# A change to a kernel

A Trainium2 kernel in Tile for eight cores. Each change is traced through the code before it is run; then its result is given, and at the end why.

## The inputs

From the reference program:

~~~python
D_MODEL = 1024
BATCH = 1
SEQ = 512
DEPTH = 2
N_MEM = 256
GROUP_WIDTH = 512
D_MIX = 4 * GROUP_WIDTH
NORM_EPS = 1e-6
RET_HEADS = 4
RET_HEAD_DIM = 128
RET_CHUNK = 128
ROPE_BASE = 10000.0
SSD_HEADS = 8
SSD_HEAD_DIM = 64
SSD_GROUPS = 2
SSD_STATE = 128
SSD_CONV = 4
SSD_CHUNK = 128
SSD_BC = SSD_GROUPS * SSD_STATE
SSD_CONV_DIM = GROUP_WIDTH + 2 * SSD_BC
SSD_NORM_GROUP = GROUP_WIDTH // SSD_GROUPS
DT_MIN = 1e-3
DT_MAX = 1e-1
A_INIT_MIN = 1.0
A_INIT_MAX = 16.0
SB_HEADS = 4
SB_HEAD_DIM = 128
SB_BLOCK = 128
MEM_HEADS = 4
MEM_HEAD_DIM = 128
IN_SIZES = (GROUP_WIDTH, GROUP_WIDTH, GROUP_WIDTH, GROUP_WIDTH,
            SSD_CONV_DIM, GROUP_WIDTH, SSD_HEADS,
            GROUP_WIDTH, GROUP_WIDTH, GROUP_WIDTH, GROUP_WIDTH,
            GROUP_WIDTH, GROUP_WIDTH)
D_IN = sum(IN_SIZES)
kernel_name = 'hymba_style_ret_ssd_stickbreak_mem'
_drawn_inputs = setup_float32
def setup_float32(seed: int = 0) -> dict:
    key = jax.random.key(0)
    ks = jax.random.split(key, 14)
    f32 = jnp.float32
    def gain(k, shape):
        return 1.0 + 0.02 * jax.random.normal(k, shape, f32)
    dt0 = jnp.exp(jax.random.uniform(ks[7], (DEPTH, SSD_HEADS), f32, math.log(DT_MIN), math.log(DT_MAX)))
    return {
        'x': jax.random.normal(ks[0], (BATCH, SEQ, D_MODEL), f32),
        'mem': jax.random.normal(ks[1], (BATCH, N_MEM, D_MODEL), f32),
        'pre_norm_g': gain(ks[2], (DEPTH, D_MODEL)),
        'post_norm_g': gain(ks[3], (DEPTH, D_MODEL)),
        'w_in': jax.random.normal(ks[4], (DEPTH, D_MODEL, D_IN), f32) * D_MODEL ** -0.5,
        'conv_w': jax.random.normal(ks[5], (DEPTH, SSD_CONV, SSD_CONV_DIM), f32) * SSD_CONV ** -0.5,
        'conv_b': 0.02 * jax.random.normal(ks[6], (DEPTH, SSD_CONV_DIM), f32),
        'dt_bias': dt0 + jnp.log(-jnp.expm1(-dt0)),
        'a_log': jnp.log(jax.random.uniform(ks[8], (DEPTH, SSD_HEADS), f32, A_INIT_MIN, A_INIT_MAX)),
        'd_skip': gain(ks[9], (DEPTH, SSD_HEADS)),
        'ssd_norm_g': gain(ks[10], (DEPTH, GROUP_WIDTH)),
        'mem_norm_g': gain(ks[11], (DEPTH, D_MODEL)),
        'w_mem_kv': jax.random.normal(ks[12], (DEPTH, D_MODEL, 2 * GROUP_WIDTH), f32) * D_MODEL ** -0.5,
        'w_out': jax.random.normal(ks[13], (DEPTH, D_MIX, D_MODEL), f32) * D_MIX ** -0.5,
    }
def setup_float32(seed=0):
    import zlib
    import numpy as np
    out = dict(_drawn_inputs(seed))
    spreads = {}
    factors = {'post_norm_g': 2.747, 'd_skip': 5.026, 'ssd_norm_g': 3.499, 'mem_norm_g': 8.0}
    for name, (base, spread) in spreads.items():
        noise = np.random.default_rng([zlib.crc32(name.encode()), seed]).standard_normal(out[name].shape)
        drawn = base * np.exp(spread * noise) if base else spread * noise
        out[name] = jnp.asarray(drawn.astype(out[name].dtype))
    for name, factor in factors.items():
        out[name] = (out[name] * factor).astype(out[name].dtype)
    return out
def setup_inputs():
    return {k: jnp.asarray(v).astype(jnp.bfloat16) for k, v in setup_float32(0).items()}
~~~

## The kernel

This version passes the check below.

~~~python
import math
import numpy as np
import ml_dtypes
import concourse.bass as bass
from concourse import mybir
from contextlib import ExitStack
F32 = mybir.dt.float32
BF = mybir.dt.bfloat16
ACT = mybir.ActivationFunctionType
ALU = mybir.AluOpType
AX = mybir.AxisListType
ENG = mybir.EngineType
GROUPS = [list(range(8))]
NEG = -1.0e30
EPS = 1e-6
SCALE = 128 ** -0.5
OFS = [0, 512, 896, 1152]
def input_shard_spec():
    return {"x": (None, ("core_a", "core_b"), None)}
def _tables():
    bf = ml_dtypes.bfloat16
    d = 128
    inv = 10000.0 ** (-np.arange(0, d, 2, dtype=np.float64) / d)
    t = np.arange(512, dtype=np.float64)
    ang = t[:, None] * inv[None, :]
    cos = np.concatenate([np.cos(ang), np.cos(ang)], 1).T
    sin = np.concatenate([np.sin(ang), np.sin(ang)], 1).T
    g = 1.0 - 2.0 ** (-5.0 - np.arange(4))
    tab = np.zeros((4, 128, 4, 512))
    for h in range(4):
        dk = g[h] ** (256 - t) * SCALE
        dq = g[h] ** (t - 256)
        tab[h, :, 0], tab[h, :, 1] = cos * dk, sin * dk
        tab[h, :, 2], tab[h, :, 3] = cos * dq, sin * dq
    p = np.arange(128)
    rot = np.zeros((128, 128))
    rot[p[64:], p[64:] - 64] = -1.0
    rot[p[:64], p[:64] + 64] = 1.0
    k_, m_ = p[:, None], p[None, :]
    consts = np.stack([
        np.eye(128),
        rot,
        np.where(k_ > m_, -1.0, 0.0),
        -np.ones((128, 128)),
        np.full((128, 128), 1.0 / 128),
        np.where(k_ <= m_, 0.0, NEG),
        np.ones((128, 128)),
        np.where(k_ < m_, 0.0, NEG),
        np.where(k_ <= m_, 1.0, 0.0),
    ], 1)
    cf = np.stack([np.eye(128), np.ones((128, 128))], 1)
    pc = np.zeros((8, 2))
    pc[:4] = (1.0, 1.0 / 128)
    pc[4:] = (SCALE, 0.0)
    return tab.astype(bf), consts.astype(bf), cf.astype(np.float32), pc.astype(np.float32)
def kernel(tc, ins, outs):
    nc = tc.nc
    V, S, G, PE = nc.vector, nc.scalar, nc.gpsimd, nc.tensor
    out = outs[0]
    pid = nc.partition_id()
    half = pid % 2
    pair = pid // 2
    grp = pid // 4
    hd = pid % 4
    tab_n, consts_n, cf_n, pc_n = _tables()
    tab_d = nc.inline_tensor(tab_n, "ropetab")
    consts_d = nc.inline_tensor(consts_n, "constsb")
    cf_d = nc.inline_tensor(cf_n, "constsf")
    pc_d = nc.inline_tensor(pc_n, "percore")
    es = ExitStack()
    cp = es.enter_context(tc.sbuf_pool(name="const", bufs=1))
    wp = es.enter_context(tc.sbuf_pool(name="wts", bufs=1))
    ap = es.enter_context(tc.sbuf_pool(name="act", bufs=1))
    pj = es.enter_context(tc.psum_pool(name="pj", bufs=3))
    ps = es.enter_context(tc.psum_pool(name="ps", bufs=5))
    def pjt(shape, dt=F32):
        return pj.tile(shape, dt, tag="pj", name="pj")
    def pst(shape, dt=F32):
        return ps.tile(shape, dt, tag="ps", name="ps")
    def st(shape, dt, tag, bufs=1):
        return ap.tile(shape, dt, tag=tag, name=tag, bufs=bufs)
    def mm(o, l, r, start=True, stop=True):
        PE.matmul(o, l, r, start=start, stop=stop, skip_group_check=True)
    def act(o, i, f, **kw):
        return S.activation(o, i, f, **kw)
    flight = []
    depth = 3
    def dma(o, i):
        d = nc.sync.dma_start(out=o, in_=i)
        if len(flight) >= depth:
            tc.add_manual_dep(d.ins, flight[-depth].ins.name,
                              mybir.DependencyInfo(mybir.DependencyClass.Sync, mybir.DependencyReason.DATA),
                              reason="bounded prefetch")
        flight.append(d)
        return d
    xf = cp.tile([128, 1024], BF, name="xf")
    nc.sync.dma_start(out=xf[:], in_=ins["x"][0])
    cb = cp.tile([128, 9, 128], BF, name="cb")
    ident, rot, ntri, nones, o128, cmask, ones, smask, kmask = (cb[:, i, :] for i in range(9))
    vec = cp.tile([64, 128], BF, name="vec")
    V.memset(vec[32:64, :], 0.0)
    nc.sync.dma_start(out=vec[0:16, :], in_=ins["pre_norm_g"].rearrange("l (k p) -> (l k) p", p=128))
    WID = dict(z=72, u=128, g=128, gm=128, k=128, q=128, qm=128, v=128, mkv=256)
    W = []
    for l in range(2):
        w = {nm: wp.tile([128, 8, wd], BF, name=f"w_{nm}{l}") for nm, wd in WID.items()}
        w["out"] = [wp.tile([128, 4, 512], BF, name=f"w_o{i}{l}") for i in range(4)]
        W.append(w)
    hcol = grp * 3592 + hd * 128
    def ld(dst, l, col, n):
        dma(dst, ins["w_in"][l][:, bass.ds(col, n)].rearrange("(k p) c -> p k c", p=128))
    def load_zu(l):
        w = W[l]
        ld(w["z"][:, :, 0:64], l, pid * 64 + 3072, 64)
        dma(w["z"][:, :, 64:72], ins["w_in"][l][:, 3584:3592].rearrange("(k p) c -> p k c", p=128))
        ld(w["u"][:, :, 0:64], l, pid * 64 + 2048, 64)
        ld(w["u"][:, :, 64:128], l, pid * 64 + 2560, 64)
    def load_in(l):
        w = W[l]
        ld(w["g"][:], l, hcol + 1536, 128)
        ld(w["gm"][:], l, pair * 128 + 6152, 128)
        if l == 0:
            load_mkv(0)
        ld(w["k"][:], l, hcol + 512, 128)
        if l == 0:
            dma(tab[:], tab_d[bass.ds(hd, 1), :, :, :].rearrange("a p c t -> (a p) c t"))
        ld(w["q"][:], l, hcol, 128)
        ld(w["qm"][:], l, pair * 128 + 5640, 128)
        ld(w["v"][:], l, hcol + 1024, 128)
    def load_mkv(l):
        for q in range(2):
            dma(W[l]["mkv"][:, :, q * 128:(q + 1) * 128],
                ins["w_mem_kv"][l][:, bass.ds(pair * 128 + q * 512, 128)].rearrange("(k p) c -> p k c", p=128))
    def load_out(l):
        for q in (1, 0, 2, 3):
            dma(W[l]["out"][q][:],
                ins["w_out"][l][q * 512:(q + 1) * 512, bass.ds(half * 512, 512)].rearrange("(t p) c -> p t c", p=128))
    memn = cp.tile([128, 2, 1024], BF, name="memn")
    cf = cp.tile([128, 2, 128], F32, name="cf")
    tab = cp.tile([128, 4, 512], BF, name="tab")
    pg = cp.tile([128, 2, 512], BF, name="pg")
    depth = 8
    dma(memn[:], ins["mem"][0].rearrange("(b p) d -> p b d", p=128))
    load_zu(0)
    nc.sync.dma_start(out=vec[32:40, :], in_=ins["ssd_norm_g"].rearrange("l (k p) -> (l k) p", p=128))
    sl = bass.ds(pid * 64, 64)
    nc.sync.dma_start(out=vec[40:48, :].rearrange("r (q c) -> r q c", q=2),
                      in_=ins["conv_w"].rearrange("l k (q c) -> (l k) q c", q=2)[:, :, sl])
    nc.sync.dma_start(out=vec[48:50, :].rearrange("r (q c) -> r q c", q=2),
                      in_=ins["conv_b"].rearrange("l (q c) -> l q c", q=2)[:, :, sl])
    dma(cf[:], cf_d[:, :, :])
    depth = 3
    load_in(0)
    dma(pg[:, 0, :], ins["post_norm_g"][0, bass.ds(half * 512, 512)].partition_broadcast(128))
    load_out(0)
    depth = 2
    load_mkv(1)
    load_zu(1)
    load_in(1)
    dma(pg[:, 1, :], ins["post_norm_g"][1, bass.ds(half * 512, 512)].partition_broadcast(128))
    load_out(1)
    identf, onesf = cf[:, 0, :], cf[:, 1, :]
    sse = cp.tile([128, 1], F32, name="sse")
    ln32 = cp.tile([128, 1], F32, name="ln32")
    epst = cp.tile([128, 1], F32, name="epst")
    ssx = cp.tile([128, 1], F32, name="ssx")
    xs = cp.tile([128, 512], F32, name="xs")
    vt = cp.tile([128, 50], F32, name="vt")
    pgk = cp.tile([128, 2, 4], F32, name="pgk")
    dconv = cp.tile([128, 2, 4, 128], BF, name="dconv")
    sc = cp.tile([128, 3, 2], F32, name="sc")
    nega = cp.tile([128, 2], F32, name="nega")
    dsk = cp.tile([64, 2, 64], BF, name="dsk")
    memT = cp.tile([128, 8, 256], BF, name="memT")
    rmem = cp.tile([128, 2], F32, name="rmem")
    rbc = cp.tile([128, 2, 128], F32, name="rbc")
    kmT = [cp.tile([128, 2, 256], BF, name=f"kmT{l}") for l in range(2)]
    vm = [cp.tile([128, 2, 128], BF, name=f"vm{l}") for l in range(2)]
    def rsqrt(o, i, scale, n=128):
        t = st([128] + list(o.shape[1:]), F32, "rst%d" % o.free_size(), 2)
        act(t[0:n], i, ACT.Ln, scale=scale, bias=epst[0:n, :])
        act(o, t[0:n], ACT.Exp, scale=-0.5)
    def exchange(dsts, srcs, **kw):
        with tc.collective(replica_groups=GROUPS, shared_outs=[d[:] for d in dsts], sems=len(dsts)) as cc:
            ns = [cc.remote_dma_broadcast_einops(d[:], s, remote_sem=rs, **kw) for d, s, rs in zip(dsts, srcs, cc.sems)]
            for d, n, rs in zip(dsts, ns, cc.sems):
                cc.wait_inc(rs, n, acquire=[d[:]])
        return dsts
    def gather(dst, src, pat):
        return exchange([dst], [src], repeat=pat)[0]
    def warm(n):
        p = pst([128, 512])
        for _ in range(n):
            mm(p[:], ident, cbf[:, 0:512])
    cbf = cb[:].rearrange("p a b -> p (a b)")
    def send_hidden(l, r1):
        hn = st([128, 512], BF, "hn", 2)
        V.tensor_scalar(hn[:], xs[:], r1[:], None, ALU.mult)
        tp = pst([128, 4, 128], BF)
        for j in range(4):
            PE.transpose(tp[:, j, :], hn[:, j * 128:(j + 1) * 128], ident)
        mine = [st([128, 2, 128], BF, "mine%d" % c, 2) for c in range(2)]
        for c in range(2):
            V.tensor_tensor(mine[c][:], tp[:, 2 * c:2 * c + 2, :],
                            pgk[:, l, 2 * c:2 * c + 2].unsqueeze(2).to_broadcast([128, 2, 128]), ALU.mult)
        return exchange([st([128, 8, 2, 128], BF, "hT%d" % c) for c in range(2)], [m[:] for m in mine],
                        repeat="R p j r -> S p R j r")
    scal = cp.tile([128, 3, 16], BF, name="scal")
    pc = cp.tile([128, 2], F32, name="pc")
    def setup():
        S.preload_act_table_set("natural_log_exp_and_others")
        S.dma_start(out=cb[:], in_=consts_d[:, :, :])
        S.dma_start(out=vec[16:32, :], in_=ins["mem_norm_g"].rearrange("l (k p) -> (l k) p", p=128))
        V.memset(epst[:], EPS)
        r1 = st([128, 1], F32, "r1", 2)
        act(st([128, 1024], BF, "mb", 1)[:], xf[:], ACT.Square, accum_out=ssx[:])
        rsqrt(r1[:], ssx[:], 1.0 / 1024)
        for i, nm in enumerate(("dt_bias", "a_log", "d_skip")):
            S.dma_start(out=scal[:, i, :], in_=ins[nm].rearrange("l h -> (l h)").partition_broadcast(128))
        V.tensor_scalar(sse[:], ssx[:], 1024 * EPS, None, ALU.add)
        V.memset(ln32[:], math.log(32.0))
        V.tensor_copy(xs[:], xf[:, bass.ds(half * 512, 512)])
        vps = pst([128, 32], BF)
        PE.transpose(vps[:], vec[0:32, :], ident[0:32, 0:32])
        V.tensor_copy(vt[:, 0:32], vps[:])
        warm(2)
        for l in range(2):
            V.tensor_copy(pgk[:, l, :], vt[:, bass.ds(half * 4 + l * 8, 4)])
        return r1
    def setup2(part):
        if part == 0:
            S.dma_start(out=pc[:], in_=pc_d[bass.ds(pid, 1), :].rearrange("a c -> (a c)").partition_broadcast(128))
            for l in range(2):
                V.tensor_copy(sc[:, :, l:l + 1], scal[:, :, bass.ds(pid + l * 8, 1)])
            act(nega[:], sc[:, 1, :], ACT.Exp)
            V.tensor_scalar(nega[:], nega[:], -1.0, None, ALU.mult)
            return
        vps = pst([128, 32], BF)
        PE.transpose(vps[:], vec[32:64, :], ident[32:64, 32:64])
        V.tensor_copy(vt[:, 32:50], vps[:, 0:18])
        conv_diag(0)
    def conv_diag(l):
        for k in range(4):
            V.tensor_scalar(dconv[:, l, k, :], ident, vt[:, 40 + l * 4 + k:41 + l * 4 + k], None, ALU.mult)
    def skip_diag():
        for l in range(2):
            V.tensor_scalar(dsk[:, l, :], ident[0:64, 0:64], sc[0:64, 2, l:l + 1], None, ALU.mult)
        conv_diag(1)
    mss = cp.tile([128, 2], F32, name="mss")
    def mem_prep():
        for b in range(2):
            act(st([128, 1024], BF, "mb", 1)[:], memn[:, b, :], ACT.Square, accum_out=mss[:, b:b + 1])
            for q in range(2):
                tp = pst([128, 4, 128], BF)
                for j in range(4):
                    PE.transpose(tp[:, j, :], memn[:, b, (q * 4 + j) * 128:(q * 4 + j + 1) * 128], ident)
                V.tensor_copy(memT[:, q * 4:(q + 1) * 4, b * 128:(b + 1) * 128], tp[:])
        rsqrt(rmem[:], mss[:], 1.0 / 1024)
    dr = cp.tile([128, 2, 128], F32, name="dr")
    def mem_norm(part):
        if part == 0:
            for b in range(2):
                V.tensor_scalar(dr[:, b, :], identf, rmem[:, b:b + 1], None, ALU.mult)
            return
        rp = pst([128, 2, 128])
        mm(rp[:], onesf, dr[:])
        V.tensor_copy(rbc[:], rp[:])
    mgt = cp.tile([128, 8, 256], BF, name="mg")
    def mem_scale_in(l):
        for k in range(8):
            V.tensor_scalar(mgt[:, k, :], memT[:, k, :], vt[:, 16 + l * 8 + k:17 + l * 8 + k], None, ALU.mult)
    def mem_kv(l):
        mg = mgt
        kp = pjt([128, 256])
        for k in range(8):
            mm(kp[:], W[l]["mkv"][:, k, 0:128], mg[:, k, :], k == 0, k == 7)
        vp = pjt([128, 2, 128])
        for b in range(2):
            for k in range(8):
                mm(vp[:, b, :], mg[:, k, b * 128:(b + 1) * 128], W[l]["mkv"][:, k, 128:256], k == 0, k == 7)
        return kp, vp
    def mem_kv_finish(l, kp, vp):
        kf = st([128, 256], F32, "kf")
        V.tensor_tensor(kf[:], kp[:], rbc[:].rearrange("p b m -> p (b m)"), ALU.mult)
        V.tensor_copy(kmT[l][:, 0, :], kf[:])
        V.tensor_tensor(kmT[l][:, 1, :], kf[:], kmT[l][:, 0, :], ALU.subtract)
        for b in range(2):
            V.tensor_scalar(vm[l][:, b, :], vp[:, b, :], rmem[:, b:b + 1], None, ALU.mult)
    def prep_weights(l):
        wv = W[l]["v"]
        s = st([128, 8], F32, "wvs")
        V.tensor_reduce(s[:], wv[:], AX.X, ALU.add)
        V.tensor_scalar(s[:], s[:], pc[:, 1:2], None, ALU.mult)
        G.tensor_tensor(wv[:], wv[:], s[:].unsqueeze(2).to_broadcast([128, 8, 128]), ALU.subtract)
    def scale_wout(l):
        for t in range(4):
            V.tensor_scalar(W[l]["out"][1][:, t, :], W[l]["out"][1][:, t, :],
                            vt[:, 32 + l * 4 + t:33 + l * 4 + t], None, ALU.mult)
    def layer(l, hT):
        w = W[l]
        kt = [(e * 4 + c * 2 + j, c, e, j) for c in range(2) for e in range(2) for j in range(2)]
        hq = [st([128, 8, 2, 64], BF, "hq%d" % c) for c in range(2)]
        def proj(nm, m, own=False, ks=range(8), p=None):
            n = 256 if own else 512
            p = p or pjt([128, n])
            src = hq if own else hT
            for i in ks:
                k, c, e, j = kt[i]
                mm(p[0:m, :], w[nm][:, k, 0:m], src[c][:, e::2, j, :], i == 0, i == 7)
            return p
        pz = proj("z", 72, ks=range(4), p=pst([128, 512]))
        pu = proj("u", 128, ks=range(4))
        if l:
            gp = proj("g", 128, ks=range(4))
        proj("z", 72, ks=range(4, 8), p=pz)
        if l == 0:
            setup2(0)
        dth = st([72, 2, 512], BF, "dth")
        V.tensor_copy(dth[64:72, 0, :], pz[64:72, :])
        V.tensor_tensor(dth[64:72, 1, :], pz[64:72, :], dth[64:72, 0, :], ALU.subtract)
        proj("u", 128, ks=range(4, 8), p=pu)
        if l == 0:
            gp = proj("g", 128)
        else:
            proj("g", 128, ks=range(4, 8), p=gp)
        dps = pst([128, 4, 8])
        for i in range(4):
            for q in range(2):
                mm(dps[:, i, :], dth[64:72, q, i * 128:(i + 1) * 128], ident[64:72, 64:72], q == 0, q == 1)
        xr = st([128, 515], BF, "xr")
        V.memset(xr[:, 0:3], 0.0)
        V.tensor_copy(xr[:, 3:515], pu[:])
        dtr = st([128, 4, 1], F32, "dtr")
        V.tensor_scalar(dtr[:], dps[:, :, bass.ds(pid, 1)], sc[:, 0, l:l + 1], None, ALU.add)
        dtr = dtr[:].rearrange("p a b -> p (a b)")
        dl = st([128, 4], F32, "dl")
        V.tensor_scalar(dl[:], dtr, 30.0, None, ALU.min)
        if l == 0:
            setup2(1)
        act(dl[:], dl[:], ACT.Exp)
        act(dl[:], dl[:], ACT.Ln, bias=1.0)
        S.preload_act_table_set("silu_and_others")
        def own_rows(c):
            V.tensor_copy(hq[c][:].rearrange("p r j f -> p (r j) f"),
                          hT[c][:, :, :, bass.ds(half * 64, 64)].rearrange("p r j f -> p (r j) f"))
        own_rows(0)
        V.tensor_tensor(dl[:], dl[:], dtr, ALU.max)
        da = st([128, 4], F32, "da")
        V.tensor_scalar(da[:], dl[:], nega[:, l:l + 1], None, ALU.mult)
        dd = st([128, 2, 4], BF, "dd")
        V.tensor_copy(dd[:, 0, :], da[:])
        V.tensor_tensor(dd[:, 1, :], da[:], dd[:, 0, :], ALU.subtract)
        own_rows(1)
        cps = pst([128, 512])
        for k in range(4):
            mm(cps[:], dconv[:, l, k, :], xr[:, k:k + 512], k == 0, k == 3)
        pm = proj("gm", 128, True)
        ac = pst([128, 4])
        for q in range(2):
            mm(ac[:], kmask, dd[:, q, :], q == 0, False)
            for i in range(3):
                mm(ac[:, i + 1:4], ones, dd[:, q, i:i + 1].to_broadcast([128, 3 - i]), False, q == 1 and i == 2)
        xc = st([128, 512], BF, "xc")
        act(xc[:], cps[:], ACT.Silu, bias=vt[:, 48 + l:49 + l])
        bcg = gather(st([64, 8, 512], BF, "bcg"), xc[64:128, :], "R p f -> S p R f")
        am = st([128, 2, 4], F32, "am")
        V.tensor_copy(am[:, 0, :], ac[:])
        V.tensor_scalar(am[:, 1, :], ac[:], -1.0, None, ALU.mult)
        dg = st([128, 4, 128], F32, "dg")
        for i in range(4):
            V.tensor_scalar(dg[:, i, :], identf, am[:, 0, i:i + 1], None, ALU.mult)
        zs = st([64, 512], BF, "zs")
        act(zs[:], pz[0:64, :], ACT.Silu)
        gate = st([128, 512], BF, "gate")
        act(gate[:], gp[:], ACT.Silu)
        kp = proj("k", 128, ks=range(4))
        xtp = pst([128, 4, 64], BF)
        for i in range(4):
            PE.transpose(xtp[:, i, :], xc[0:64, i * 128:(i + 1) * 128], ident[0:64, 0:64])
        xdt = st([128, 4, 64], BF, "xdt")
        V.tensor_tensor(xdt[:], xtp[:], dl[:].unsqueeze(2).to_broadcast([128, 4, 64]), ALU.mult)
        gm = st([128, 256], BF, "gm")
        act(gm[:], pm[:], ACT.Silu)
        S.preload_act_table_set("natural_log_exp_and_others")
        abc = pst([128, 512])
        mm(abc[:], onesf, dg[:].rearrange("p i n -> p (i n)"))
        if l == 0:
            skip_diag()
        dm = st([128, 4, 128], F32, "dm")
        V.tensor_tensor(dm[:], abc[:].rearrange("p (i n) -> p i n", i=4), cmask.unsqueeze(1).to_broadcast([128, 4, 128]), ALU.add)
        proj("k", 128, ks=range(4, 8), p=kp)
        bc = st([128, 2, 512], BF, "bc")
        for q in range(2):
            for e in range(2):
                (V if q else G).tensor_copy(bc[e * 64:(e + 1) * 64, q, :], bcg[:, bass.ds(grp * 2 + (q * 4 + e), 1), :].rearrange("p a f -> p (a f)"))
        L = st([128, 1280], BF, "L")
        kT = st([128, 512], BF, "kT")
        for j in range(4):
            act(L[:, OFS[j]:OFS[j] + 128], dm[:, j, :], ACT.Exp, bias=am[:, 1, j:j + 1])
            if j < 3:
                act(L[:, OFS[j] + 128:OFS[j] + 512 - 128 * j], abc[:, (j + 1) * 128:512], ACT.Exp, bias=am[:, 1, j:j + 1])
            if j == 1:
                act(kT[:], kp[:], ACT.Copy)
        if l == 0:
            mem_norm(1)
            mem_kv_finish(0, *mem_kv(0))
        M = st([128, 1280], BF, "M")
        for j in range(4):
            wd = 512 - 128 * j
            cbp = pjt([128, 512]) if j < 2 else pst([128, 512])
            mm(cbp[:, 0:wd], bc[:, 0, j * 128:(j + 1) * 128], bc[:, 1, j * 128:512])
            V.tensor_tensor(M[:, OFS[j]:OFS[j] + wd], cbp[:, 0:wd], L[:, OFS[j]:OFS[j] + wd], ALU.mult)
        tk = st([128, 2, 512], BF, "rp", 2)
        with tc.If(pid < 4):
            V.tensor_tensor(tk[:, 0, :], kT[:], tab[:, 0, :], ALU.mult)
            V.tensor_tensor(tk[:, 1, :], kT[:], tab[:, 1, :], ALU.mult)
        qp = proj("q", 128)
        qT = st([128, 512], BF, "qT")
        act(qT[:], qp[:], ACT.Copy, scale=pc[:, 0:1])
        yss = pst([64, 512])
        mm(yss[:], dsk[:, l, :], xc[0:64, :], True, False)
        for j in range(4):
            mm(yss[:, j * 128:512], xdt[:, j, :], M[:, OFS[j]:OFS[j] + 512 - 128 * j], False, j == 3)
        if l == 0:
            prep_weights(0)
        oss = st([64, 4, 2, 128], BF, "oss")
        yf = st([64, 512], F32, "yf")
        act(yf[:], yss[:], ACT.Copy)
        G.tensor_tensor(oss[:, :, 0, :], yf[:].rearrange("p (a f) -> p a f", a=4), zs[:].rearrange("p (a f) -> p a f", a=4), ALU.mult)
        G.tensor_copy(oss[:, :, 1, :], oss[:, :, 0, :])
        (rss,) = exchange([st([64, 8, 128], BF, "rss")], [oss[:].rearrange("p a e f -> p (a e) f")], rearrange="R p S f -> S p R f")
        oa = st([128, 4, 2, 192], BF, "oa")
        vv = st([128, 4, 128], BF, "vv")
        qmT = st([128, 2, 256], BF, "qmT")
        pe_ = st([128, 2, 256], BF, "pe_")
        pT = st([128, 2, 256], BF, "pT")
        sm = st([128, 2], F32, "sm")
        mx = st([128, 2], F32, "mx")
        def values(ib=range(4), p=None):
            p = p or pjt([128, 4, 128])
            for i in ib:
                for n, (k, c, e, j) in enumerate(kt):
                    mm(p[:, i, :], hT[c][:, 2 * i + e, j, :], w["v"][:, k, :], n == 0, n == 7)
            return p
        def qm_low(qmp):
            V.scalar_tensor_tensor(qmT[:, 1, :], qmp[:], SCALE, qmT[:, 0, :], ALU.mult, ALU.subtract)
        def mem_logits():
            ml = pjt([128, 2, 256])
            for b in range(2):
                for i, (qa, ka) in enumerate(((0, 0), (0, 1), (1, 0))):
                    mm(ml[:, b, :], qmT[:, qa, b * 128:(b + 1) * 128], kmT[l][:, ka, :], i == 0, i == 2)
            return ml
        def mem_max(ml):
            V.tensor_reduce(mx[:], ml[:], AX.X, ALU.max, negate=True)
        def mem_exp(ml):
            for b in range(2):
                act(pe_[:, b, :], ml[:, b, :], ACT.Exp, bias=mx[:, b:b + 1], accum_out=sm[:, b:b + 1])
        def mem_scale():
            V.reciprocal(sm[:], sm[:])
            for b in range(2):
                V.tensor_scalar(pe_[:, b, :], pe_[:, b, :], sm[:, b:b + 1], None, ALU.mult)
        def mem_t():
            pt = pjt([128, 2, 256], BF)
            for b in range(2):
                for m in range(2):
                    PE.transpose(pt[:, m, b * 128:(b + 1) * 128], pe_[:, b, m * 128:(m + 1) * 128], ident)
            V.tensor_copy(pT[:], pt[:])
        def mem_y():
            ym = pjt([128, 256])
            for m in range(2):
                mm(ym[:], vm[l][:, m, :], pT[:, m, :], m == 0, m == 1)
            V.tensor_tensor(oa[:, :, 0, 128:192], ym[:].rearrange("p (a f) -> p a f", a=4), gm[:].rearrange("p (a f) -> p a f", a=4), ALU.mult)
        sn = st([128, 4, 128], BF, "sn")
        rg = st([128, 2, 128], F32, "rg")
        sq = st([64, 8, 128], BF, "sq")
        def gn_square():
            act(sq[:], rss[:], ACT.Square)
        def gn_sum():
            gs = pst([128, 2, 128])
            for g in range(2):
                for i in range(4):
                    mm(gs[:, g, :], ones[0:64, :], sq[:, g * 4 + i, :], i == 0, i == 3)
            return gs
        def gn_scale(parts):
            for i in parts:
                e, g = i // 2, i % 2
                V.tensor_tensor(sn[e * 64:(e + 1) * 64, g * 2:(g + 1) * 2, :], rss[:, g * 4 + e:g * 4 + 4:2, :],
                                rg[0:64, g:g + 1, :].to_broadcast([64, 2, 128]), ALU.mult)
        def emit(y, f):
            V.tensor_tensor(oa[:, :, 0, 0:128], y.rearrange("p (a f) -> p a f", a=4), f.rearrange("p (a f) -> p a f", a=4), ALU.mult)
            V.tensor_copy(oa[:, :, 1, :], oa[:, :, 0, :])
        def sat(tl, j, lo, n):
            b = 256 if j == 3 else 0
            return tl[min(j, 2)][:, b + lo:b + lo + n]
        rng = {2: (896, 384), 1: (512, 384), 0: (0, 512)}
        def stick():
            lg = [pst([128, 512]), pst([128, 384]), pst([128, 384])]
            for j in (3, 2, 1, 0):
                mm(sat(lg, j, 0, 512 - 128 * j), kT[:, j * 128:(j + 1) * 128], qT[:, j * 128:512], j != 2, False)
                mm(sat(lg, j, 0, 128), ident, smask, False, j != 3)
            qmp = proj("qm", 128, True)
            ex = st([128, 1280], F32, "ex")
            spb = st([128, 1280], BF, "spb")
            lb = st([128, 1280], BF, "lb")
            wt = st([128, 1280], BF, "wt")
            for b in (2, 1, 0):
                a, n = rng[b]
                V.tensor_scalar(ex[:, a:a + n], lg[b][:, 0:n], 30.0, None, ALU.min)
                act(ex[:, a:a + n], ex[:, a:a + n], ACT.Exp)
                act(ex[:, a:a + n], ex[:, a:a + n], ACT.Ln, bias=1.0)
                if b == 2:
                    act(qmT[:, 0, :], qmp[:], ACT.Copy, scale=SCALE)
            qm_low(qmp)
            vp = values(range(2))
            ml = mem_logits()
            values(range(2, 4), vp)
            def sp(b):
                a, n = rng[b]
                V.tensor_tensor(spb[:, a:a + n], lg[b][:, 0:n], ex[:, a:a + n], ALU.max)
                V.scalar_tensor_tensor(lb[:, a:a + n], lg[b][:, 0:n], 30.0, ex[:, a:a + n], ALU.min, ALU.subtract)
            def tail(b):
                js = (3, 2) if b == 2 else (b,)
                for j in js:
                    n = 512 - 128 * j
                    mm(sat(lg, j, 0, n), ntri, spb[:, OFS[j]:OFS[j] + n], j != 2, False)
                    for j2 in range(3, j, -1):
                        n2 = 512 - 128 * j2
                        mm(sat(lg, j, (j2 - j) * 128, n2), nones, spb[:, OFS[j2]:OFS[j2] + n2], False, False)
                    mm(sat(lg, j, 0, n), ident, lb[:, OFS[j]:OFS[j] + n], False, j != 3)
            def weights(b):
                a, n = rng[b]
                act(wt[:, a:a + n], lg[b][:, 0:n], ACT.Exp)
            sp(2)
            V.tensor_tensor(spb[:, 512:896], lg[1][:, 0:384], ex[:, 512:896], ALU.max)
            mem_max(ml)
            V.scalar_tensor_tensor(lb[:, 512:896], lg[1][:, 0:384], 30.0, ex[:, 512:896], ALU.min, ALU.subtract)
            sp(0)
            mem_exp(ml)
            tail(2)
            weights(2)
            tail(1)
            weights(1)
            act(vv[:], vp[:], ACT.Copy)
            gn_square()
            mem_scale()
            mem_t()
            tail(0)
            weights(0)
            gs = gn_sum()
            rsqrt(rg[:], gs[:], 1.0 / 256)
            mem_y()
            y = pst([128, 512])
            for j in (3, 2, 1, 0):
                n = 512 - 128 * j
                mm(y[:, j * 128:512], vv[:, j, :], wt[:, OFS[j]:OFS[j] + n], j == 3, j == 0)
            emit(y[:], gate[:])
            gn_scale(range(4))
            warm(8)
        def retention():
            rt = {}
            def rope(nm, src, b):
                t1 = st([128, 2, 512], BF, "rp", 2)
                V.tensor_tensor(t1[:, 0, :], src[:], tab[:, b, :], ALU.mult)
                V.tensor_tensor(t1[:, 1, :], src[:], tab[:, b + 1, :], ALU.mult)
                return t1
            def rotate(nm, t1):
                r = pst([128, 512])
                mm(r[:], ident, t1[:, 0, :], True, False)
                mm(r[:], rot, t1[:, 1, :], False, True)
                rt[nm] = st([128, 512], BF, nm)
                act(rt[nm][:], r[:], ACT.Copy)
            tq = rope("qr", qT, 2)
            rotate("kr", tk)
            rotate("qr", tq)
            qmp = proj("qm", 128, True)
            act(qmT[:, 0, :], qmp[:], ACT.Copy, scale=SCALE)
            qm_low(qmp)
            sT = st([128, 1280], BF, "wt")
            for j in range(4):
                n = 512 - 128 * j
                s = pst([128, 512])
                mm(s[:, 0:n], rt["kr"][:, j * 128:(j + 1) * 128], rt["qr"][:, j * 128:512])
                V.tensor_tensor(sT[:, OFS[j]:OFS[j] + 128], s[:, 0:128], kmask, ALU.mult)
                if j < 3:
                    act(sT[:, OFS[j] + 128:OFS[j] + n], s[:, 128:n], ACT.Copy)
            ml = mem_logits()
            mem_max(ml)
            mem_exp(ml)
            vp = values()
            gn_square()
            act(vv[:], vp[:], ACT.Copy)
            mem_scale()
            mem_t()
            gs = gn_sum()
            rsqrt(rg[:], gs[:], 1.0 / 256)
            y = pjt([128, 512])
            for j in range(4):
                n = 512 - 128 * j
                mm(y[:, j * 128:512], vv[:, j, :], sT[:, OFS[j]:OFS[j] + n], j == 0, j == 3)
            gn_scale(range(2))
            y2 = st([128, 512], BF, "y2")
            act(y2[:], y[:], ACT.Square)
            mem_y()
            yg = st([128, 512], F32, "yg")
            V.tensor_tensor(yg[:], y[:], gate[:], ALU.mult)
            warm(1)
            vr = pst([128, 512])
            mm(vr[:], o128, y2[:])
            rv = st([128, 512], F32, "rv")
            rsqrt(rv[:], vr[:], 1.0)
            gn_scale(range(2, 4))
            emit(yg[:], rv[:])
            warm(12)
        with tc.If(pid < 4) as cmp:
            retention()
        with cmp.Else():
            stick()
        (r,) = exchange([st([128, 8, 192], BF, "ra")], [oa[:].rearrange("p a e f -> p (a e) f")],
                        rearrange="R p S f -> S p R f")
        if l == 0:
            scale_wout(l)
            mem_scale_in(1)
        rm = st([128, 8, 64], BF, "rm")
        V.tensor_copy(rm[:], r[:, :, 128:192])
        yo = [pst([128, 256]), pst([128, 256])]
        early = [(4 + t, sn[:, t, :]) for t in range(4)]
        late = [(t, r[:, t, 0:128]) for t in range(4)] + [(8 + t, r[:, 4 + t, 0:128]) for t in range(4)]
        late += [(12 + t, rm[:, 2 * t:2 * t + 2, :].rearrange("p a f -> p (a f)")) for t in range(4)]
        for i, (t, lh) in enumerate(early):
            for c in range(2):
                mm(yo[c][:], lh, w["out"][t // 4][:, t % 4, c * 256:(c + 1) * 256], i == 0, False)
        warm(3)
        stats = st([128, 2, 4], F32, "stats", 2)
        t_ = st([128, 512], F32, "yt")
        V.memset(stats[:], 0.0)
        for c in range(2):
            cs = slice(c * 256, (c + 1) * 256)
            for i, (t, lh) in enumerate(late):
                mm(yo[c][:], lh, w["out"][t // 4][:, t % 4, cs], False, i == 11)
            V.tensor_tensor(t_[:, cs], yo[c][:], pg[:, l, cs], ALU.mult)
            act(st([128, 256], BF, "junk", 2)[:], yo[c][:], ACT.Square, accum_out=stats[:, c, 0:1])
            V.scalar_tensor_tensor(st([128, 256], BF, "junk2", 2)[:], xs[:, cs], 2.0, t_[:, cs], ALU.mult, ALU.mult, accum_out=stats[:, c, 2:3])
            V.scalar_tensor_tensor(st([128, 256], BF, "junk2", 2)[:], t_[:, cs], 1.0, t_[:, cs], ALU.mult, ALU.mult, accum_out=stats[:, c, 1:2])
        t = t_
        sg = gather(st([128, 8, 2, 4], F32, "sg"), stats[:], "R p h f -> S p R h f")
        if l == 0:
            kv1 = mem_kv(1)
            warm(14)
        tot = st([128, 4], F32, "tot", 2)
        V.tensor_reduce(tot[:], sg[:, bass.ds(pair * 2, 2), :, :].rearrange("p c h f -> p f (c h)"), AX.X, ALU.add)
        tot = tot[:].unsqueeze(1)
        r = st([128, 1], F32, "rr", 2)
        rsqrt(r[:], tot[:, 0, 0:1], 1.0 / 1024)
        if l == 1:
            xo = st([128, 2, 256], BF, "xo")
            for c in range(2):
                V.scalar_tensor_tensor(xo[:, c, :], t[:, c * 256:(c + 1) * 256], r[:], xs[:, c * 256:(c + 1) * 256], ALU.mult, ALU.add)
            return xo
        u = st([128, 1], F32, "u")
        V.scalar_tensor_tensor(u[:], tot[:, 0, 1:2], r[:], tot[:, 0, 2:3], ALU.mult, ALU.add)
        V.scalar_tensor_tensor(xs[:], t[:], r[:], xs[:], ALU.mult, ALU.add)
        r1 = st([128, 1], F32, "r1", 2)
        ul = st([128, 1], F32, "ul")
        act(ul[:], u[:], ACT.Ln, scale=r[:], bias=sse[:])
        act(r1[:], ul[:], ACT.Exp, scale=-0.5, bias=ln32[:])
        hT = send_hidden(1, r1)
        mem_kv_finish(1, *kv1)
        prep_weights(1)
        scale_wout(1)
        warm(7)
        return hT
    with tc.manual_schedule(engines={ENG.Activation, ENG.DVE, ENG.PE, ENG.Pool}):
        r1 = setup()
        hT = send_hidden(0, r1)
        mem_prep()
        mem_scale_in(0)
        warm(3)
        mem_norm(0)
        hT = layer(0, hT)
        xo = layer(1, hT)
        fin = [st([128, 8, 256], BF, "hT%d" % c) for c in range(2)]
        exchange(fin, [xo[:, c, :] for c in range(2)], repeat="R p f -> S p R f")
        for c in range(2):
            for e in range(2):
                [nc.sync, nc.scalar][e].dma_start(
                    out=out[0].rearrange("(r p) c -> p r c", p=128)[:, :, e * 512 + c * 256:e * 512 + (c + 1) * 256],
                    in_=fin[c][:, e::2, :])
    es.close()
~~~

## The check

Each version is built for the chip and then run in the instruction-level simulator with its race detector on. The run must end, and the outputs must be finite and agree with the reference within bounds. A version can fail by a data race, a semaphore race, a deadlock, NaN or inf, wrong values, a read of memory that it has not written, or a refusal by the build. The simulator fills memory that was never written with NaN and refuses most reads of bytes that still belong to an earlier tile. Tile gives a tile its slot at its first write; tiles of one tag take their slots in the order in which the code first writes them, while other ready work may be reordered; a deadlock over slots is found when the kernel is built.

## Change 1, to the kernel above

~~~diff
--- before.py
+++ after.py
@@ -195,10 +195,11 @@
     cbf = cb[:].rearrange("p a b -> p (a b)")
     def send_hidden(l, r1):
         hn = st([128, 512], BF, "hn", 2)
-        V.tensor_scalar(hn[:], xs[:], r1[:], None, ALU.mult)
         tp = pst([128, 4, 128], BF)
-        for j in range(4):
-            PE.transpose(tp[:, j, :], hn[:, j * 128:(j + 1) * 128], ident)
+        for c in range(2):
+            V.tensor_scalar(hn[:, c * 256:(c + 1) * 256], xs[:, c * 256:(c + 1) * 256], r1[:], None, ALU.mult)
+            for j in (2 * c, 2 * c + 1):
+                PE.transpose(tp[:, j, :], hn[:, j * 128:(j + 1) * 128], ident)
         mine = [st([128, 2, 128], BF, "mine%d" % c, 2) for c in range(2)]
         for c in range(2):
             V.tensor_tensor(mine[c][:], tp[:, 2 * c:2 * c + 2, :],
@@ -213,7 +214,10 @@
         S.dma_start(out=vec[16:32, :], in_=ins["mem_norm_g"].rearrange("l (k p) -> (l k) p", p=128))
         V.memset(epst[:], EPS)
         r1 = st([128, 1], F32, "r1", 2)
-        act(st([128, 1024], BF, "mb", 1)[:], xf[:], ACT.Square, accum_out=ssx[:])
+        sx = st([128, 2], F32, "sx")
+        act(st([128, 1024], BF, "mb", 1)[:, 0:512], xf[:, 0:512], ACT.Square, accum_out=sx[:, 0:1])
+        V.scalar_tensor_tensor(st([128, 512], BF, "hn", 2)[:], xf[:, 512:1024], 1.0, xf[:, 512:1024], ALU.mult, ALU.mult, accum_out=sx[:, 1:2])
+        V.tensor_tensor(ssx[:], sx[:, 0:1], sx[:, 1:2], ALU.add)
         rsqrt(r1[:], ssx[:], 1.0 / 1024)
         for i, nm in enumerate(("dt_bias", "a_log", "d_skip")):
             S.dma_start(out=scal[:, i, :], in_=ins[nm].rearrange("l h -> (l h)").partition_broadcast(128))
@@ -315,6 +319,11 @@
         proj("z", 72, ks=range(4, 8), p=pz)
         if l == 0:
             setup2(0)
+        def own_rows(c):
+            V.tensor_copy(hq[c][:].rearrange("p r j f -> p (r j) f"),
+                          hT[c][:, :, :, bass.ds(half * 64, 64)].rearrange("p r j f -> p (r j) f"))
+        own_rows(0)
+        own_rows(1)
         dth = st([72, 2, 512], BF, "dth")
         V.tensor_copy(dth[64:72, 0, :], pz[64:72, :])
         V.tensor_tensor(dth[64:72, 1, :], pz[64:72, :], dth[64:72, 0, :], ALU.subtract)
@@ -340,17 +349,12 @@
         act(dl[:], dl[:], ACT.Exp)
         act(dl[:], dl[:], ACT.Ln, bias=1.0)
         S.preload_act_table_set("silu_and_others")
-        def own_rows(c):
-            V.tensor_copy(hq[c][:].rearrange("p r j f -> p (r j) f"),
-                          hT[c][:, :, :, bass.ds(half * 64, 64)].rearrange("p r j f -> p (r j) f"))
-        own_rows(0)
         V.tensor_tensor(dl[:], dl[:], dtr, ALU.max)
         da = st([128, 4], F32, "da")
         V.tensor_scalar(da[:], dl[:], nega[:, l:l + 1], None, ALU.mult)
         dd = st([128, 2, 4], BF, "dd")
         V.tensor_copy(dd[:, 0, :], da[:])
         V.tensor_tensor(dd[:, 1, :], da[:], dd[:, 0, :], ALU.subtract)
-        own_rows(1)
         cps = pst([128, 512])
         for k in range(4):
             mm(cps[:], dconv[:, l, k, :], xr[:, k:k + 512], k == 0, k == 3)
@@ -399,11 +403,10 @@
             act(L[:, OFS[j]:OFS[j] + 128], dm[:, j, :], ACT.Exp, bias=am[:, 1, j:j + 1])
             if j < 3:
                 act(L[:, OFS[j] + 128:OFS[j] + 512 - 128 * j], abc[:, (j + 1) * 128:512], ACT.Exp, bias=am[:, 1, j:j + 1])
-            if j == 1:
-                act(kT[:], kp[:], ACT.Copy)
         if l == 0:
             mem_norm(1)
             mem_kv_finish(0, *mem_kv(0))
+        V.tensor_copy(kT[:], kp[:])
         M = st([128, 1280], BF, "M")
         for j in range(4):
             wd = 512 - 128 * j
@@ -510,7 +513,6 @@
                 act(ex[:, a:a + n], ex[:, a:a + n], ACT.Ln, bias=1.0)
                 if b == 2:
                     act(qmT[:, 0, :], qmp[:], ACT.Copy, scale=SCALE)
-            qm_low(qmp)
             vp = values(range(2))
             ml = mem_logits()
             values(range(2, 4), vp)
@@ -531,9 +533,9 @@
                 a, n = rng[b]
                 act(wt[:, a:a + n], lg[b][:, 0:n], ACT.Exp)
             sp(2)
-            V.tensor_tensor(spb[:, 512:896], lg[1][:, 0:384], ex[:, 512:896], ALU.max)
+            qm_low(qmp)
+            sp(1)
             mem_max(ml)
-            V.scalar_tensor_tensor(lb[:, 512:896], lg[1][:, 0:384], 30.0, ex[:, 512:896], ALU.min, ALU.subtract)
             sp(0)
             mem_exp(ml)
             tail(2)
@@ -541,21 +543,22 @@
             tail(1)
             weights(1)
             act(vv[:], vp[:], ACT.Copy)
-            gn_square()
             mem_scale()
-            mem_t()
             tail(0)
             weights(0)
-            gs = gn_sum()
-            rsqrt(rg[:], gs[:], 1.0 / 256)
+            mem_t()
             mem_y()
             y = pst([128, 512])
             for j in (3, 2, 1, 0):
                 n = 512 - 128 * j
                 mm(y[:, j * 128:512], vv[:, j, :], wt[:, OFS[j]:OFS[j] + n], j == 3, j == 0)
+            gn_square()
             emit(y[:], gate[:])
+            warm(2)
+            gs = gn_sum()
+            rsqrt(rg[:], gs[:], 1.0 / 256)
             gn_scale(range(4))
-            warm(8)
+            warm(6)
         def retention():
             rt = {}
             def rope(nm, src, b):
@@ -622,25 +625,30 @@
             mem_scale_in(1)
         rm = st([128, 8, 64], BF, "rm")
         V.tensor_copy(rm[:], r[:, :, 128:192])
-        yo = [pst([128, 256]), pst([128, 256])]
+        CS = [slice(0, 320), slice(320, 512)]
+        yo = [pst([128, 320]), pst([128, 192])]
         early = [(4 + t, sn[:, t, :]) for t in range(4)]
         late = [(t, r[:, t, 0:128]) for t in range(4)] + [(8 + t, r[:, 4 + t, 0:128]) for t in range(4)]
         late += [(12 + t, rm[:, 2 * t:2 * t + 2, :].rearrange("p a f -> p (a f)")) for t in range(4)]
         for i, (t, lh) in enumerate(early):
             for c in range(2):
-                mm(yo[c][:], lh, w["out"][t // 4][:, t % 4, c * 256:(c + 1) * 256], i == 0, False)
+                mm(yo[c][:], lh, w["out"][t // 4][:, t % 4, CS[c]], i == 0, False)
         warm(3)
         stats = st([128, 2, 4], F32, "stats", 2)
         t_ = st([128, 512], F32, "yt")
         V.memset(stats[:], 0.0)
         for c in range(2):
-            cs = slice(c * 256, (c + 1) * 256)
+            cs = CS[c]
+            n = cs.stop - cs.start
             for i, (t, lh) in enumerate(late):
                 mm(yo[c][:], lh, w["out"][t // 4][:, t % 4, cs], False, i == 11)
             V.tensor_tensor(t_[:, cs], yo[c][:], pg[:, l, cs], ALU.mult)
-            act(st([128, 256], BF, "junk", 2)[:], yo[c][:], ACT.Square, accum_out=stats[:, c, 0:1])
-            V.scalar_tensor_tensor(st([128, 256], BF, "junk2", 2)[:], xs[:, cs], 2.0, t_[:, cs], ALU.mult, ALU.mult, accum_out=stats[:, c, 2:3])
-            V.scalar_tensor_tensor(st([128, 256], BF, "junk2", 2)[:], t_[:, cs], 1.0, t_[:, cs], ALU.mult, ALU.mult, accum_out=stats[:, c, 1:2])
+            act(st([128, n], BF, "junk%d" % c)[:], yo[c][:], ACT.Square, accum_out=stats[:, c, 0:1])
+            V.scalar_tensor_tensor(st([128, n], BF, "jv%d" % c)[:], xs[:, cs], 2.0, t_[:, cs], ALU.mult, ALU.mult, accum_out=stats[:, c, 2:3])
+            if c == 0:
+                act(st([128, n], BF, "junk%d" % c)[:], t_[:, cs], ACT.Square, accum_out=stats[:, c, 1:2])
+            else:
+                V.scalar_tensor_tensor(st([128, n], BF, "jv%d" % c)[:], t_[:, cs], 1.0, t_[:, cs], ALU.mult, ALU.mult, accum_out=stats[:, c, 1:2])
         t = t_
         sg = gather(st([128, 8, 2, 4], F32, "sg"), stats[:], "R p h f -> S p R h f")
         if l == 0:
~~~

### Trace

1. The diff, hunk by hunk.
   - `send_hidden`: `hn` is scaled in two 256-column halves, with two transposes after each into `tp` (tag "ps").
   - `setup`: the square sum is split. ScalarE takes `xf[:, 0:512]` into `sx[:, 0:1]`, VectorE takes the rest into `sx[:, 1:2]`, and an add writes `ssx`. New tag "sx"; one extra tile of tag "hn".
   - `own_rows` is moved up, before `dth`.
   - The `kT` copy moves from ScalarE, inside the `L` loop, to VectorE after `mem_kv_finish`.
   - `stick`: `qm_low(qmp)` moves from before `values` to after `sp(2)`; `sp(1)` replaces its two inlined lines.
   - `stick` tail: `mem_t`, `gn_square`, `gn_sum`, `rsqrt` and the `warm` calls are reordered.
   - Output projection: the split becomes 320/192. New tags are "junk0", "junk1", "jv0" and "jv1", and one square moves to ScalarE.

2. `send_hidden`. Trip c=0 writes `hn[:, 0:256]` and transposes j=0,1. Trip c=1 writes `hn[:, 256:512]` and transposes j=2,3. Each transpose reads columns that have just been written. `tp` is [128,4,128] BF, 1024 bytes, inside one bank. The transposes overwrite, with even contiguous runs of 128. Every slice of `mine` reads written columns. This closes.

3. `setup`. Are both halves of `sx` written before the add? `accum_out=sx[:, 0:1]` and `accum_out=sx[:, 1:2]` precede `V.tensor_tensor(ssx[:], sx[:, 0:1], sx[:, 1:2], ALU.add)`. Tile draws the cross-engine wait and the same-engine wait on VectorE. The two inputs are SBUF operands starting at partition 0. The throwaway `hn` tile takes one of two slots and `send_hidden(0)` takes the other. Nobody reads the throwaway, so it releases. `sse` reads `ssx` later in the code. This closes.

4. `own_rows` before `dth`. It reads `hT[c]` and writes `hq[c]`; both are allocated above it. `hT[1]` is also needed by the second half of the `pz` projection, on which `dth` waits anyway. The only reads of `hq` are `pm = proj("gm", 128, True)` and the later `qm` projections, all below. In layer 1, the earlier `hq` readers are layer 0's `gm` and `qm` matmuls, finished on PE well before. This closes.

5. `kT` on VectorE. Could holding `kp` across `mem_kv` exhaust the three "pj" slots? The layer 0 order is `pu`, `gp`, `pm`, `kp`, then the `kp` and `vp` of `mem_kv`. `pu` is read by the `xr` copy, `gp` by `act(gate[:], gp[:], ACT.Silu)` and `pm` by `act(gm[:], pm[:], ACT.Silu)`, all issued before `mem_kv`. So the live set is `kp` plus two, exactly three. `mem_kv_finish` frees two, and `V.tensor_copy(kT[:], kp[:])` frees the third.
   The fourth tile, `cbp` at j=0, waits only on those VectorE reads, none of which waits on `cbp`. There is no cycle. The first readers of `kT`, namely `tk` and the logits, come after the copy. PSUM fp32 into SBUF bf16 is a legal VectorE read. This closes.

6. `stick`, `qm_low`. The function writes the low part of the memory query:
   `V.scalar_tensor_tensor(qmT[:, 1, :], qmp[:], SCALE, qmT[:, 0, :], ALU.mult, ALU.subtract)`.
   The order after the change is: the loop over b with `act(qmT[:, 0, :], qmp[:], ACT.Copy, scale=SCALE)`; `vp = values(range(2))`; `ml = mem_logits()`; `values(range(2, 4), vp)`; `sp(2)`; `qm_low(qmp)`.
   Does `mem_logits` read the low part? Its inner loop is `for i, (qa, ka) in enumerate(((0, 0), (0, 1), (1, 0)))`, with stationary operand `qmT[:, qa, b * 128:(b + 1) * 128]`.
   - Trip b=0, i=0: `qmT[:, 0, 0:128]`, written.
   - Trip b=0, i=1: the same operand, written.
   - Trip b=0, i=2: `qmT[:, 1, 0:128]`, with no earlier write in this branch.
   - Trip b=1, i=2: `qmT[:, 1, 128:256]`, likewise.

7. Could Tile put the write first? Dependencies follow the order in which instructions are traced, so a read followed by a write becomes write-after-read: `qm_low` waits for the matmul. PE and VectorE are also both under `tc.manual_schedule`. The edge fixes the wrong order instead of removing it, so the two accesses do not race.

8. Could another writer have filled those bytes? `qmT = st([128, 2, 256], BF, "qmT")` is made once per layer, and only `retention` and `stick` write it. `retention` is traced first and calls `qm_low(qmp)` before its own `mem_logits`, so the builder sees a write to the tile and the slot is given. On cores 4 to 7, however, `with tc.If(pid < 4) as cmp:` is not taken, so that write never executes. Tag "qmT" has one buffer, and layer 0 is its first use. On these four cores the bytes of `qmT[:, 1, :]` hold the simulator's fill at layer 0's first third matmul.

9. Consequence. `ml` sums hi·hi, hi·lo and the unwritten operand, so every logit on cores 4 to 7 is NaN if execution continues. `mem_max`, `mem_exp`, `pe_`, `pT` and `mem_y` carry it into `oa[:, :, 0, 128:192]`, which is exchanged with all cores. In layer 1 the same read would meet layer 0's low part.

10. Rest of the `stick` hunk. `sp(1)` expands to the two removed operations over `rng[1] = (512, 384)`, the same operands. `mem_t` still follows `mem_scale` and precedes `mem_y`. `gn_square` precedes `gn_sum`, which precedes `rsqrt`, which precedes `gn_scale`.
    Slots in "pj": `qmp`, `vp` and `ml` fill all three. `mem_t` needs one, and `ml` is released by `mem_exp`, issued before it. Slots in "ps": three `lg` tiles, then `y`, `warm` and `gs`, five in number at worst with some already read. These close.

11. Output projection. `CS` gives 320 and 192 columns: 1280 and 768 bytes, each inside one 2 KiB bank, together 512. `yo` tiles are separate, so the two groups' starts clear different banks. `pg`, `xs` and `t_` are sliced by the same `cs`. For c=0 the entries `stats[:, 0, 0]`, `[0, 2]` and `[0, 1]` are written; for c=1 likewise. Tag "junk0" is written twice by ScalarE in one order, with no reader. The later 256-wide slices in `xo` read the whole `t_`. The two junk pairs replace "junk" and "junk2" with little change in space. This closes.

12. Weighing. Every hunk but one closes. The moved `qm_low` leaves the third product of `mem_logits` reading `qmT[:, 1, :]` in layer 0 on cores 4 to 7 before anything has written it, on every schedule. The first event is a read of never-written memory; NaN in the logits is its result and the nearest alternative label. The forecast is failure by that read.

Verdict before the run: it reads memory that it has not written, or goes out of bounds (chance of passing: 3 in 100).

### Result

The version read memory that it had not written, or went out of bounds.

~~~text
concourse.bass_interp.WorkerFailure: Worker process crashed during simulation: 5 (exit code 1), 6 (exit code 1), 7 (exit code 1), 8 (exit code 1)
Worker 5 raised RuntimeError: Attempt to read data for sbuf tensor qmT_553 (id: 105) accessed memory that's uninitialized
(The other workers' errors are in this exception's `raised`, and on stderr.)
~~~

## Trying a fix

Steps 6 and 8 found this fault. The tensor of the message, `qmT_553`, is the tile `qmT`, and workers 5 to 8, one-based, are cores 4 to 7, which take `stick`. The repair must put `qm_low(qmp)` before `mem_logits()` again; the rest of the hunk can stay.

~~~diff
--- before.py
+++ after.py
@@ -515,4 +515,5 @@
                     act(qmT[:, 0, :], qmp[:], ACT.Copy, scale=SCALE)
             vp = values(range(2))
+            qm_low(qmp)
             ml = mem_logits()
             values(range(2, 4), vp)
@@ -534,5 +535,4 @@
                 act(wt[:, a:a + n], lg[b][:, 0:n], ACT.Exp)
             sp(2)
-            qm_low(qmp)
             sp(1)
             mem_max(ml)
~~~

Both halves of `qmT` are now written before any product reads them: ScalarE writes the high part inside the loop, VectorE the low part before `mem_logits()`. `qmp` is released earlier, so the "pj" slots only get looser. VectorE waits on the `b == 2` copy, which needs nothing after it. The remaining risk is a second fault in the reordered tail or the 320/192 split, hidden so far by this one; steps 10 and 11 hold on a recount. Chance of passing: 88 in 100.

The patched version passed the check.

The pass confirms that with `qm_low(qmp)` traced before `mem_logits()` the run ends with right outputs; the version was not run on a chip. The patch cures the fault and gives up one part of the change, the low half's place behind `sp(2)` on VectorE. "steps 10 and 11 hold" overlooks step 10's count: it lists six "ps" tiles.

## Why change 1 failed

Tile takes a dependency from the traced order: a write traced after a read waits for that read and cannot supply it. A write in an arm that a core does not take gives that core no bytes. Before change 1, `qm_low(qmp)` stood directly before `vp = values(range(2))`, and so ahead of the third product in `mem_logits`.

A chip would be harmed too, by the code: the logits of layer 0 would add a product with leftover SBUF bytes, and layer 1 would use layer 0's low part. Not run.

The trace in hindsight. The forecast before the run was right. Step 6 decided it, with step 8 excluding the `retention` write and step 7 fixing the order.

Step 10 is false in "five in number at worst" as a count of what it lists: three `lg`, `y`, `warm` and `gs` are six. The tag has five slots, and `gs` can take one because `weights(2)`, traced earlier, is the last reader of `lg[2]`.

The patched version's pass covers the other hunks together, for the simulator; none of them was run alone.

To carry over. When a producer call is moved down past other calls, expand every helper it passes and check which parts of the tile that helper reads; where the call stands in one arm of an `If`, a write in the other arm does not serve cores that skip it.
